# A change to a kernel

A Trainium2 kernel in Tile. Each change is traced through the code before it is run; then its result is given, and at the end why.

## The inputs

From the reference program:

~~~python
D_MODEL = 1024
BATCH = 1
SEQ = 256
DEPTH = 2
DEC_BATCH = 1
DEC_SEQ = 512
PAST_LEN = 128
EPS = 1e-6
NEG_INF = -1e30
Q_BLOCK = 128
CONV_CH = 256
CONV_WIDTH = 31
SGU_CH = 256
SGU_GROUPS = 4
SGU_CHUNK = 128
MLA_HEADS = 4
MLA_Q_RANK = 256
MLA_KV_RANK = 128
MLA_NOPE = 64
MLA_ROPE = 32
MLA_V = 64
MLA_THETA = 10000.0
DIL_GROUPS = ((128, 1), (512, 4), (2048, 16))
N_DIL = 3
DIL_HEADS = 4
DIL_HEAD_DIM = 64
ROPE_THETA = 500000.0
ROPE_DIMS = DIL_HEAD_DIM // 4
N_BRANCH = 4
D_FF = 2816
FFN_CONV_WIDTH = 3
N_A = 2 * CONV_CH
N_B = 2 * SGU_CH
N_C = MLA_Q_RANK + MLA_KV_RANK + MLA_ROPE
N_D = 3 * N_DIL * DIL_HEADS * DIL_HEAD_DIM
N_G = N_BRANCH * D_MODEL
N_IN = N_A + N_B + N_C + N_D + N_G
IN_SPLITS = (N_A, N_A + N_B, N_A + N_B + N_C, N_A + N_B + N_C + N_D)
kernel_name = 'hybrid_gated_encoder'
~~~

The reference program's inputs, by name, type and shape:

~~~text
x_prompt: float32 [1, 256, 1024]
x_sample: float32 [1, 512, 1024]
attn_norm: float32 [2, 1024]
w_in: float32 [2, 1024, 7840]
conv_w: float32 [2, 31, 256]
conv_b: float32 [2, 256]
conv_ln_g: float32 [2, 256]
conv_ln_b: float32 [2, 256]
conv_w_o: float32 [2, 256, 1024]
sgu_ln_g: float32 [2, 256]
sgu_ln_b: float32 [2, 256]
sgu_w_s: float32 [2, 4, 128, 128]
sgu_b_s: float32 [2, 4, 128]
sgu_w_o: float32 [2, 256, 1024]
mla_g_cq: float32 [2, 256]
mla_g_ckv: float32 [2, 128]
mla_w_uq: float32 [2, 256, 384]
mla_w_ukv: float32 [2, 128, 512]
mla_g_qn: float32 [2, 96]
mla_g_kn: float32 [2, 96]
mla_w_o: float32 [2, 256, 1024]
dil_g_qn: float32 [2, 64]
dil_g_kn: float32 [2, 64]
dil_w_o: float32 [2, 256, 1024]
w_out: float32 [2, 1024, 1024]
ffn_norm: float32 [2, 1024]
ffn_w_up: float32 [2, 1024, 5632]
ffn_conv_w: float32 [2, 3, 5632]
ffn_conv_b: float32 [2, 5632]
ffn_w_down: float32 [2, 2816, 1024]
~~~

## The kernel

This version passes the check below. Parts that the changes do not touch are left out, as marked.

~~~python
import math
from contextlib import ExitStack
import numpy as np
import concourse.bass as bass
import concourse.tile as tile
from concourse import mybir
F32 = mybir.dt.float32
F32R = mybir.dt.float32r
I32 = mybir.dt.int32
AF = mybir.ActivationFunctionType
ALU = mybir.AluOpType
AX = mybir.AxisListType
DEPTH = 2
EPS = 1e-6
BIG = 1e30
NS, NP = 512, 256
NT = NS + NP
# ... lines 18 to 24 stand in the diff
HC = {}
def _table(dst, items):
    o = 0
    for name, n in items:
        dst[name] = (o, n)
        o += n
    return o
N_MC = _table(MC, (("conv_w", 62), ("conv_b", 2), ("cln_g", 2), ("cln_b", 2), ("sgu_b", 4), ("gcq", 2), ("gckv", 1), ("mrow", 64), ("drow", 32), ("mcol", 2), ("dcol", 2)))
N_FC = _table(FC, (("an", 8), ("fn", 8), ("fw", 132), ("fb", 44)))
N_HC = _table(HC, (("ident", 128), ("qs", 1), ("m0", 256), ("m2s", 128), ("m1p", 128), ("m2p", 128),
                   ("dc0", 48), ("ds0", 48), ("dc1", 48), ("ds1", 48), ("mc", 96), ("ms", 96)))
N_HK = N_HC - 384
# ... lines 37 to 40 left out
def layer_units(i, l):
    w_in = i["w_in"][l]
    out = []
    def tok(w):
        for k in range(w.shape[0] // 128):
            out.append(w[128 * k:128 * k + 128])
# ... lines 47 to 88 left out
def host_consts():
# ... lines 90 to 104 left out
    dil = np.stack([4 * p, 4 * p + 1, 4 * p + 2, 4 * p + 3, 2 * p, 2 * p + 1], 1)
    for nm, pos in (("0", nat), ("1", dil)):
# ... lines 107 to 147 left out
class Net:
    WB = 11
    RB = 3
    NB = 24
    def __init__(self, ctx, tc, depth, widths, xin, wu, mcd, fcd, mud, hcd, out):
        self.tc, self.nc, self.depth, self.widths = tc, tc.nc, depth, widths
        self.xin, self.wu, self.mcd, self.fcd, self.mud, self.out = xin, wu, mcd, fcd, mud, out
        self.hcd = hcd
        def pool(name, **kw):
            return ctx.enter_context(tc.tile_pool(name=name, bufs=1, **kw))
        self.pc = pool("const")
        self.pw = pool("w")
        self.ph = pool("h")
# ... lines 161 to 163 left out
        self.now = 0.0
        self.fast, self.slow = [], []
        self.ui = self.pi = self.di = 0
        self.live = 0
# ... lines 168 to 170 left out
        self.nrm = {}
# ... lines 172 to 177 left out
    def f(self, name):
        o, n = FC[name]
        return self.fct[:, o:o + n]
    def nm(self, s):
        self.n += 1
        return f"{s}_{self.n}"
    def mm_ps(self):
        return self.pps.tile([128, 1024], F32, tag="mm", name=self.nm("mm"), bufs=2)
    def ps(self, shape=(128, 512)):
        return self.pps.tile(list(shape), F32, tag="ps", name=self.nm("ps"), bufs=4)
    def st(self, n):
        return self.pc.tile([128, n], F32, tag=f"st{(n + 7) // 8}", name=self.nm("st"), bufs=8)
    def b(self, shape=(128, NT), dt=F32):
        return self.ph.tile(list(shape), dt, tag="b", name=self.nm("b"), bufs=self.NB)
    def s(self, n=512):
        return self.pm.tile([128, n], F32, tag="s", name=self.nm("s"), bufs=self.ns)
    def q(self, us):
        self.now += us
        if self.lo_due:
            self.flush_lo()
        self.step(self.now)
    def step(self, t):
        for e in list(self.fast):
            while e[0] <= t:
                try:
                    e[0] = max(e[0], self.now - 2.0) + next(e[1])
                except StopIteration:
                    self.fast.remove(e)
                    break
        if self.slow and self.slow[0][0] <= t:
            e = self.slow[0]
            try:
                e[0] = max(e[0], self.now - 2.0) + next(e[1])
            except StopIteration:
                self.slow.pop(0)
                if self.slow:
                    self.slow[0][0] = self.now
    def go_fast(self, gen, delay=0.0):
        self.fast.append([self.now + delay, gen])
    def go(self, gen):
        e = [self.now, gen]
        self.slow.append(e)
        return e
    def drain(self, e=None):
        while (e in self.slow) if e is not None else (self.slow or self.fast):
# ... lines 223 to 232 stand in the diff
            self.live += 1
            n = self.widths[i % len(self.widths)]
            hi = self.pw.tile([128, n], F32R, tag="whi", name=self.nm("whi"), bufs=self.WB)
            nc.scalar.copy(hi, self.raws[i])
            self.lo_due.append((i, n, hi))
            if len(self.lo_due) > 1:
                self.flush_lo(1)
    def load_raw(self):
        total = self.depth * len(self.widths)
        while self.di < total and self.di < self.pi + self.RB - len(self.lo_due):
            nu = len(self.widths)
            n = self.widths[self.di % nu]
            raw = self.pw.tile([128, n], F32, tag="raw", name=self.nm("raw"), bufs=self.RB)
            self.nc.sync.dma_start(out=raw, in_=self.wu[self.di // nu, self.di % nu, :, 0:n])
            self.raws[self.di] = raw
            self.di += 1
    def flush_lo(self, keep=0):
        nc = self.nc
        while len(self.lo_due) > keep:
            i, n, hi = self.lo_due.pop(0)
            lo = self.pw.tile([128, n], F32R, tag="wlo", name=self.nm("wlo"), bufs=self.WB)
            nc.vector.tensor_sub(lo, self.raws.pop(i), hi.bitcast(F32))
            self.ready[i] = (hi, lo)
            self.load_raw()
    def unit(self):
        if self.ui not in self.ready:
            self.top_up()
            self.flush_lo()
        u = self.ready.pop(self.ui)
        self.ui += 1
        return u
    def release(self):
        self.live -= 1
        self.top_up()
    def split(self, hi, lo, src, scale=1.0):
        nc = self.nc
        if isinstance(scale, float) and scale == 1.0:
            nc.scalar.copy(hi, src)
            nc.vector.tensor_sub(lo, src, hi.bitcast(F32))
        else:
            nc.scalar.activation(hi, src, AF.Identity, scale=scale)
            nc.vector.scalar_tensor_tensor(lo, src, scale, hi.bitcast(F32), op0=ALU.mult, op1=ALU.subtract)
    def fm(self, segs, wts, xs, rel=0):
        nc = self.nc
        K = len(wts)
        us = 3 * sum(c1 - c0 for _, c0, c1 in segs) / 2400.0
        for k in range(K):
            wh, wl = wts[k]
            xh, xl = xs[k]
            for i, (w, x) in enumerate(((wh, xh), (wh, xl), (wl, xh))):
                for ap, c0, c1 in segs:
                    nc.tensor.matmul(ap, w, x[:, c0:c1], start=(k == 0 and i == 0), stop=(k == K - 1 and i == 2))
            if rel and k % rel == rel - 1:
                self.release()
            self.q(us)
    def fm_k(self, units):
# ... lines 289 to 362 stand in the diff
        nc = self.nc
        p = self.ps([128, 2, 128])
        for f in range(2):
            nc.tensor.transpose(p[:, f, :], src[:, 128 * f:128 * f + 128], self.ident)
        for f in range(2):
            self.split(b[f][0][:, 128 * t:128 * t + 128], b[f][1][:, 128 * t:128 * t + 128], p[:, f, :], scale)
    def rope_tables(self, dst, cos, sin, row, n, sc):
# ... lines 370 to 372 left out
        for i, tb in enumerate((cos, sin)):
# ... lines 374 to 377 left out
    def rope(self, r, tab, t, nt, n):
        nc = self.nc
        shp = [128, 2 * nt, 4, 2 * n]
        w = self.pm.tile(shp, F32, tag="rt", name=self.nm("rt"), bufs=1)
# ... lines 382 to 387 left out
    def pipe(self, jobs, w):
        n = len(jobs)
        for i in range(n + 2):
            for group in (((0, 0), (6, 2)), ((1, 0), (3, 1)), ((2, 0), (4, 1), (5, 2))):
                for f, back in group:
                    j = i - back - int(f == 6)
                    if 0 <= j < n:
                        jobs[j][f]()
                yield w / 3.0
        for j in (n - 1,):
# ... lines 398 to 423 stand in the diff
        ms = self.st(12)
        nc.vector.tensor_scalar(ms[:, 0:6], self.css[:, 0:6], 1.0 / 256, EPS, op0=ALU.mult, op1=ALU.add)
        nc.vector.tensor_scalar(ms[:, 6:12], self.css[:, 6:12], 1.0 / 128, EPS, op0=ALU.mult, op1=ALU.add)
        r = self.rsqrt(ms, 12)
        wuq, wuk = self.b(), self.b((128, 512))
        nc.sync.dma_start(out=wuq, in_=self.mud[self.l, :, 0:768])
        nc.sync.dma_start(out=wuk, in_=self.mud[self.l, :, 768:1280])
        tab = self.b((128, 2, 6, 2, 32))
        self.rope_tables(tab, self.h("mc"), self.h("ms"), self.m("mrow"), 16, -(96.0 ** -0.5))
# ... lines 433 to 435 left out
        cT = [self.b() for _ in range(3)]
        gains = (self.m("gcq")[:, 0:1], self.m("gcq")[:, 1:2], self.m("gckv")[:, 0:1])
        for t0, n in SEQS:
            for t in range(t0, t0 + n):
                c = self.cz[t]
# ... lines 441 to 443 left out
            for f in range(3):
                p = self.ps()
                for t in range(n):
                    nc.tensor.transpose(p[:, 128 * t:128 * t + 128], self.cz[t0 + t][:, 128 * f:128 * f + 128],
                                        self.ident)
                nc.scalar.activation(cT[f][:, 128 * t0:128 * (t0 + n)], p[:, 0:128 * n], AF.Identity, scale=gains[f])
                yield 0.7
        v = [self.b((128, 3, 256)) for _ in range(2)]
        qk = []
        held = []
        for t in range(8):
# ... lines 455 to 462 left out
            cols = slice(128 * t, 128 * t + 128)
# ... lines 464 to 472 left out
            ss = self.st(8)
# ... lines 474 to 483 left out
            ms = self.st(8)
# ... lines 485 to 505 left out
        jobs = [self.mla_job(t0, n, t, hh, qkT, v, b) for t0, n in SEQS for t in range(t0, t0 + n) for hh in range(4)]
        yield from self.pipe(jobs, 1.7)
    def mla_job(self, t0, n, t, hh, qkT, v, b):
# ... lines 509 to 527 left out
        def copy():
            e["PT"] = PT = self.s(S)
            pt = e.pop("pt")
            if hh % 2:
                nc.scalar.copy(PT, pt[:, 0:S])
            else:
                nc.vector.tensor_copy(PT, pt[:, 0:S])
            e["r"] = r = self.st(1)
            nc.vector.reciprocal(r, e["l"])
        def value():
            e["po"] = po = self.ps((128, 64))
            PT = e.pop("PT")
            for kb in range(n):
                nc.tensor.matmul(po, PT[:, 128 * kb:128 * kb + 128],
                                 v[(t0 + kb) // 3][:, (t0 + kb) % 3, 64 * hh:64 * hh + 64], start=(kb == 0),
                                 stop=(kb == n - 1))
        def done():
            if hh == 0:
                self.mo = self.pm.tile([128, 256], F32, tag="mo", name=self.nm("mo"), bufs=2)
            nc.vector.tensor_scalar_mul(self.mo[:, 64 * hh:64 * hh + 64], e.pop("po"), e["r"])
            if hh == 3:
                self.go_fast(self.late_bin(b, self.mo, t), 1.0)
        return score, low, expo, turn, copy, value, done
    def late_bin(self, b, o, t, scale=1.0):
        self.to_bin(b, o, t, scale)
        yield 0.0
    def dcols(self, g, t):
        if g == 0:
            return slice(128 * t, 128 * t + 128)
        if t < 4:
            return slice(t, NS, 4)
        return slice(NS + t - 4, NT, 2)
    def dil_proj(self, g):
        nc = self.nc
        us = [self.unit() for _ in range(8)]
        qT = [self.b() for _ in range(2)]
        kT = [self.b() for _ in range(2)]
        for t in range(0, 6, 2):
# ... lines 566 to 590 stand in the diff
        dr = self.st(32)
        nc.vector.tensor_copy(dr, self.m("drow"))
        self.rope_tables(self.dtab[:, 0], self.h("dc0"), self.h("ds0"), self.m("drow"), 8, -0.125)
        self.rope_tables(self.dtab[:, 1], self.h("dc1"), self.h("ds1"), dr, 8, -0.125)
        dcol = self.m("dcol")
        nc.vector.tensor_mul(dcol[:, 0:1], dcol[:, 0:1], self.h("qs")[:, 0:1])
        yield 0.0
    def dil_sum(self, sq, dst):
        self.nc.vector.tensor_reduce(dst, sq.rearrange("p (h d) -> p h d", h=8), axis=AX.X, op=ALU.add)
        yield 0.0
    def dil_norm(self, g, t, ds, ss, qT, kT):
        nc = self.nc
        ms = self.st(16)
        nc.vector.tensor_scalar(ms, ss, 1.0 / 64, EPS, op0=ALU.mult, op1=ALU.add)
        r = self.rsqrt(ms, 16)
        yield 3.0
        ds = [d.rearrange("p (a h d) -> p a h d", a=2, h=4) for d in ds]
        for x in range(2):
            d = ds[x].rearrange("p a h d -> p (a h) d")
            nc.vector.tensor_mul(d, d, r[:, 8 * x:8 * x + 8].unsqueeze(2).broadcast_to([128, 8, 64]))
            self.rope(ds[x][:, :, :, 0:16], self.dtab[:, int(g > 0)], t + x, 1, 8)
            ds[x] = d
        yield 2.5
        dcol = self.m("dcol")
        for x in range(2):
            q = self.ps([128, 4, 128])
            for i in range(4):
                nc.tensor.transpose(q[:, i, :], ds[x][:, 2 * i:2 * i + 2, :], self.ident)
            cols = slice(128 * (t + x), 128 * (t + x) + 128)
            for i in range(2):
                nc.scalar.activation(qT[i][:, cols], q[:, i, :], AF.Identity, scale=dcol[:, 0:1])
                nc.vector.tensor_scalar_mul(kT[i][:, cols], q[:, 2 + i, :], dcol[:, 1:2])
            yield 0.7
    def dil_attn(self, g, qT, kT, v):
# ... lines 625 to 644 left out
        jobs = []
# ... lines 646 to 652 left out
    def dil_job(self, g, si, t0, n, i0, nt, par, qT, kT, v, vs, sh):
        nc = self.nc
        if g == 0:
            lo, hi = max(0, 128 * i0 - 64), min(128 * n, 128 * i0 + 192)
# ... lines 657 to 660 left out
            ts = ((t0 + i0, 128 * t0 + lo),)
        else:
            mk = self.h("m0")[:, 64:192] if (g, si) == (1, 0) else self.h(f"m{g}" + "sp"[si])
            W = 128
            ts = tuple((t, 128 * t) for t in (t0 + i0, t0 + i0 + 1))
# ... lines 666 to 683 left out
        def expo():
            P = e["P"]
            for x in range(nt):
                for y in range(2):
                    nc.scalar.activation(P[:, 2 * x + y, :], P[:, 2 * x + y, :], AF.Exp,
                                         bias=sh["om"][:, x, y, par:par + 1], scale=-1.0,
                                         accum_out=sh["ol"][:, x, y, par:par + 1])
# ... lines 691 to 700 left out
        def copy():
            pt = e.pop("pt")
            e["PT"] = PT = self.s().rearrange("p (a q) -> p a q", a=4)
            if W == 192:
                for z, (a, c, _) in enumerate(blocks):
                    nc.vector.tensor_copy(PT[0:c - a, 2 * z:2 * z + 2, :], pt[0:c - a, 2 * z:2 * z + 2, :])
            else:
                nc.vector.tensor_copy(PT, pt)
        def value():
            PT = e.pop("PT")
            e["po"] = po = self.ps([128, nt, 2, 64])
            for x, (t, _) in enumerate(ts):
                for y in range(2):
                    hc = slice(64 * (2 * y + par), 64 * (2 * y + par) + 64)
# ... lines 715 to 733 left out
    def dil_merge(self):
# ... lines 735 to 745 left out
        for t in range(6):
# ... lines 747 to 750 left out
            mn = self.st(4)
            nc.vector.tensor_tensor(mn, nmx[:, 0, :], nmx[:, 1, :], op=ALU.min)
            nc.vector.tensor_tensor(mn, mn, nmx[:, 2, :], op=ALU.min)
            e = self.st(12)
            e3 = e.rearrange("p (g h) -> p g h", g=3)
            nc.vector.tensor_tensor(e3, mn.unsqueeze(1).broadcast_to([128, 3, 4]), nmx, op=ALU.subtract)
            nc.scalar.activation(e, e, AF.Exp)
            yield 1.0
            el = self.st(12).rearrange("p (g h) -> p g h", g=3)
            nc.vector.tensor_mul(el, e3, sx[:, :, 0:4])
            L = self.st(4)
            nc.vector.tensor_reduce(L, el.rearrange("p g h -> p h g"), axis=AX.X, op=ALU.add)
            rl = self.st(4)
            nc.vector.reciprocal(rl, L)
            w = self.st(12).rearrange("p (g h) -> p g h", g=3)
# ... lines 766 to 775 left out
    def conv_proj(self):
        nc = self.nc
        hc = [self.b() for _ in range(2)]
        for f in range(2):
            pa = self.mm_ps()
# ... lines 781 to 792 stand in the diff
        acc = [self.b() for _ in range(2)]
        w = self.m("conv_w")
        b2 = self.st(6)
        nc.vector.tensor_scalar_mul(b2[:, 0:2], self.m("conv_b"), 2.0)
        nc.vector.tensor_scalar_mul(b2[:, 2:4], self.m("cln_g"), 0.5)
        nc.vector.tensor_scalar_mul(b2[:, 4:6], self.m("cln_b"), 0.5)
        for f in range(2):
            nc.vector.tensor_scalar(acc[f], hc[f], w[:, 31 * f + 15:31 * f + 16], b2[:, f:f + 1],
                                    op0=ALU.mult, op1=ALU.add)
            yield 1.0
            for k in range(31):
# ... lines 804 to 806 left out
                for c0, c1 in ((0, NS), (NS, NT)):
                    o0, o1 = max(c0, c0 - d), min(c1, c1 - d)
                    nc.vector.scalar_tensor_tensor(acc[f][:, o0:o1], hc[f][:, o0 + d:o1 + d],
                                                   w[:, 31 * f + k:31 * f + k + 1], acc[f][:, o0:o1],
                                                   op0=ALU.mult, op1=ALU.add)
                yield 1.3
        mv = self.st(12)
        ct = []
        for t in range(6):
            p = self.ps([128, 2, 128])
# ... lines 817 to 821 left out
            nc.scalar.copy(c.rearrange("p (f q) -> p f q", f=2), p)
# ... lines 823 to 826 left out
            ct.append(c)
        ms = self.st(6)
        nc.vector.tensor_scalar_add(ms, mv.rearrange("p (t a) -> p t a", a=2)[:, :, 1], 4 * EPS)
        r = self.rsqrt(ms, 6)
        yield 1.5
        self.bins[0] = b = self.bin_tiles()
        for t in range(6):
            nc.vector.tensor_scalar(ct[t], ct[t], mv[:, 2 * t:2 * t + 1], r[:, t:t + 1], op0=ALU.subtract,
                                    op1=ALU.mult)
        yield 1.0
        for t0, n in SEQS:
            S = 128 * n
            cols = slice(128 * t0, 128 * (t0 + n))
            for f in range(2):
                p = self.ps()
# ... lines 842 to 844 left out
                nc.scalar.activation(y, p[:, 0:S], AF.Identity, scale=self.m("cln_g")[:, f:f + 1],
                                     bias=self.m("cln_b")[:, f:f + 1])
                th = self.s(S)
                nc.scalar.activation(th, p[:, 0:S], AF.Tanh, scale=b2[:, 2 + f:3 + f], bias=b2[:, 4 + f:5 + f])
                yield 1.5
                nc.vector.scalar_tensor_tensor(y, th, 1.0, y, op0=ALU.add, op1=ALU.mult)
                self.split(b[f][0][:, cols], b[f][1][:, cols], y, 0.5)
                yield 1.0
    def sgu(self):
        us = [self.unit() for _ in range(8)]
        self.bins[1] = b = self.bin_tiles()
# ... lines 856 to 872 stand in the diff
        yield 0.8
        nc.scalar.activation(q, q, AF.Tanh, scale=math.sqrt(2.0 / math.pi))
        yield 0.8
        nc.vector.scalar_tensor_tensor(u, q, 1.0, u, op0=ALU.add, op1=ALU.mult)
        bs = self.st(6)
        nc.vector.bn_stats(bs, u[:, 256:512])
        mv = self.st(2)
        nc.vector.bn_aggr(mv, bs)
        ms = self.st(1)
        nc.vector.tensor_scalar_add(ms, mv[:, 1:2], 4 * EPS)
        r = self.rsqrt(ms, 1)
        yield 1.5
        vv = u[:, 256:512]
        nc.vector.tensor_scalar(vv, vv, mv[:, 0:1], r, op0=ALU.subtract, op1=ALU.mult)
        nc.gpsimd.tensor_mul(vv, vv, self.sln[:, 0:256])
        nc.gpsimd.tensor_add(vv, vv, self.sln[:, 256:512])
        yield 3.0
        ws = self.ws
        po = self.ps([128, 4, 64])
        for g in range(4):
            nc.tensor.matmul(po[:, g, :], ws[:, 128 * g:128 * g + 128], vv[:, 64 * g:64 * g + 64], start=True,
                             stop=True)
        yield 0.5
        y = self.s(256)
        nc.vector.tensor_add(y.rearrange("p (g d) -> p g d", g=4), po,
                             self.m("sgu_b").unsqueeze(2).broadcast_to([128, 4, 64]))
        nc.gpsimd.tensor_mul(y, y, u[:, 0:256])
        yield 2.0
        self.to_bin(b, y, t, 0.5)
        yield 0.0
    def gating(self, bi, first, last):
        nc = self.nc
        b = self.bins[bi]
        for m in range(8):
            p = self.mm_ps()
            us = [self.unit(), self.unit()]
            if m % 2 == 0:
# ... lines 910 to 916 stand in the diff
                    [(wo[0][:, o + 128 * k:o + 128 * k + 128], wo[1][:, o + 128 * k:o + 128 * k + 128])
                     for k in range(2)], b, rel=2 * (m % 2))
            nc.vector.scalar_tensor_tensor(t, t, 1.0, y[:, 0:NT], op0=ALU.add, op1=ALU.mult)
            if first:
                self.acc.append(t)
# ... lines 922 to 924 left out
            if last:
                hi, lo = self.b(dt=F32R), self.b(dt=F32R)
                self.mg.append((hi, lo))
                self.go_fast(self.late_split(hi, lo, a), 2.0)
                self.acc[m] = None
        self.bins[bi] = None
    def late_split(self, hi, lo, a):
        nc = self.nc
        nc.scalar.activation(hi, a, AF.Identity, scale=0.5)
# ... lines 934 to 944 stand in the diff
        self.xs = []
        self.norm_begin()
        src = self.xin if self.l == 0 else self.xsp
        for m in range(8):
            x = self.b()
            nc.sync.dma_start(out=x, in_=src[m])
            self.xs.append(x)
# ... lines 952 to 961 stand in the diff
                    p = self.ps()
                else:
                    if i % 4 == 0:
# ... lines 965 to 974 stand in the diff
        n = c1 - c0
        nc.vector.scalar_tensor_tensor(u[:, c0 + 1:c1], z[:, 0:n - 1], w[:, 3 * col:3 * col + 1], u[:, c0 + 1:c1],
                                       op0=ALU.mult, op1=ALU.add)
        nc.vector.scalar_tensor_tensor(u[:, c0:c1 - 1], z[:, 1:n], w[:, 3 * col + 2:3 * col + 3], u[:, c0:c1 - 1],
                                       op0=ALU.mult, op1=ALU.add)
    def ffn_mid(self, u, z, col):
        self.nc.scalar.activation(u, z, AF.Identity, scale=self.f("fw")[:, 3 * col + 1:3 * col + 2],
                                  bias=self.f("fb")[:, col:col + 1])
    def ffn_half(self, col):
# ... lines 984 to 989 stand in the diff
        return u
    def ffn_first(self, cols):
# ... lines 992 to 1001 stand in the diff
    def ffn_glu(self, a, b, hi, lo):
        nc = self.nc
        t = self.s(NT)
        nc.scalar.activation(t, a, AF.Tanh, scale=0.5)
        yield 1.2
        nc.vector.scalar_tensor_tensor(t, t, 1.0, a, op0=ALU.add, op1=ALU.mult)
        nc.gpsimd.tensor_mul(t, t, b)
        yield 3.0
        nc.scalar.activation(hi, t, AF.Identity, scale=0.5)
        yield 1.2
        nc.vector.scalar_tensor_tensor(lo, t, 0.5, hi.bitcast(F32), op0=ALU.mult, op1=ALU.subtract)
        yield 0.0
    def ffn(self):
# ... lines 1015 to 1017 left out
        for si, step in enumerate(FF_ORDER):
            j0, n = FF_GROUPS[int(step[1])]
            if step[0] == "u":
                for j in range(j0, j0 + n):
# ... lines 1022 to 1024 left out
                        a, b = self.ffn_half(j), self.ffn_half(NFF + j)
                    gs[j] = self.b(dt=F32R), self.b(dt=F32R)
                    self.go_fast(self.ffn_glu(a, b, *gs[j]), 0.5)
                continue
            last = si == len(FF_ORDER) - 1
            xs = [gs.pop(j) for j in range(j0, j0 + n)]
# ... lines 1031 to 1045 stand in the diff
                    self.fm(self.full(p), us, xs_, rel)
                    nc.vector.tensor_add(x, x, p[:, 0:NT])
# ... lines 1048 to 1054 stand in the diff
        return fct
    def run(self):
        nc, tc = self.nc, self.tc
        self.xsp = self.pd.tile([8, 128, NT], F32, tag="xsp", name="xsp", bufs=1)
        self.hc = self.pc.tile([128, N_HK], F32, tag="hc", name="hc")
        self.ident = self.h("ident")
        self.ones = self.pc.tile([128, 128], F32, tag="ones", name="ones")
        self.mhalf = self.pc.tile([128, 16], F32, tag="mhalf", name="mhalf")
        nc.vector.memset(self.ones, 1.0)
# ... lines 1064 to 1111 stand in the diff
        nc, pm = self.nc, self.pm
        self.mct = pm.tile([128, N_MC], F32, tag="mc", name=self.nm("mc"))
        nc.sync.dma_start(out=self.mct, in_=self.mcd[self.l])
        self.do = self.pd.tile([3, NT, 264], F32, tag="do", name=self.nm("do"), bufs=2)
        self.rc = self.b((128, 384))
        nc.sync.dma_start(out=self.rc, in_=self.hcd[:, N_HK:N_HC])
        self.dtab = pm.tile([128, 2, 2, 6, 2, 16], F32, tag="dtab", name=self.nm("dtab"))
# ... lines 1119 to 1122 left out
        self.go_fast(self.dil_tables(), 14.0)
        hc = self.conv_proj()
# ... lines 1125 to 1130 left out
        ea = self.go(self.conv_post(hc))
        del hc, t
# ... lines 1133 to 1141 left out
def build(tc, depth, widths, xin, wu, mcd, fcd, mud, hcd, out):
# ... lines 1143 to 1146 left out
def pack(inputs, depth=DEPTH):
    i = {k: np.asarray(v) for k, v in inputs.items()}
    x = np.concatenate([i["x_sample"][0], i["x_prompt"][0]], axis=0)
    xin = np.ascontiguousarray(x.T).reshape(8, 128, NT)
    us = [layer_units(i, l) for l in range(depth)]
# ... lines 1152 to 1176 left out
~~~

## The check

Each version is built for the chip and then run in the instruction-level simulator with its race detector on. The run must end, and the outputs must be finite and agree with the reference within bounds. A version can fail by a data race, a semaphore race, a deadlock, NaN or inf, wrong values, a read of memory that it has not written, or a refusal by the build. The simulator fills memory that was never written with NaN and refuses most reads of bytes that still belong to an earlier tile. Tile gives a tile its slot at its first write; tiles of one tag take their slots in the order in which the code first writes them, while other ready work may be reordered; a deadlock over slots is found when the kernel is built.

## Change 1, to the kernel above

~~~diff
--- before.py
+++ after.py
@@ -18,7 +18,7 @@
 SEQS = ((0, 4), (4, 2))
 GATE_ORDER = (2, 1, 3, 0)
 NFF = 22
-FF_GROUPS = ((0, 4), (4, 4), (8, 4), (12, 4), (16, 4), (20, 2))
+FF_GROUPS = ((0, 2), (2, 4), (6, 4), (10, 4), (14, 4), (18, 4))
 FF_ORDER = ("u0", "u1", "d0", "u2", "d1", "u3", "d2", "u4", "d3", "u5", "d4", "d5")
 MC = {}
 FC = {}
@@ -223,10 +223,10 @@
             t = min([x[0] for x in self.fast] + [x[0] for x in self.slow[:1]])
             self.now = max(self.now, t)
             self.step(self.now)
-    def top_up(self):
+    def top_up(self, n=WB):
         nc = self.nc
         total = self.depth * len(self.widths)
-        while self.pi < total and self.live < self.WB:
+        while self.pi < total and self.live < n:
             self.load_raw()
             i = self.pi
             self.pi += 1
@@ -289,74 +289,98 @@
         return [(u[0][:, 128 * k:128 * k + 128], u[1][:, 128 * k:128 * k + 128]) for u in units for k in range(4)]
     def full(self, p):
         return ((p[:, 0:NS], 0, NS), (p[:, NS:NT], NS, NT))
-    def tm(self, ap, cols, wts, rel=0):
+    def tm(self, outs, wts, rel=0):
         nc = self.nc
         n = wts[0][0].shape[-1]
         for k in range(8):
             hh, hl = self.hs[k]
             wh, wl = wts[k]
-            for i, (x, w) in enumerate(((hh, wh), (hh, wl), (hl, wh))):
-                nc.tensor.matmul(ap, x[:, cols], w, start=(k == 0 and i == 0), stop=(k == 7 and i == 2))
+            for ap, cols in outs:
+                for i, (x, w) in enumerate(((hh, wh), (hh, wl), (hl, wh))):
+                    nc.tensor.matmul(ap, x[:, cols], w, start=(k == 0 and i == 0), stop=(k == 7 and i == 2))
             if rel and k % rel == rel - 1:
                 self.release()
-            self.q(3 * n / 2400.0)
+            self.q(3 * n * len(outs) / 2400.0)
     def rsqrt(self, ms, n):
         r = self.st(n)
         self.nc.gpsimd.tensor_tensor(r, ms, self.mhalf[:, 0:n], op=ALU.pow)
         return r
     def norm_begin(self):
         t = self.pc.tile([128, NT], F32, tag="ssq", name=self.nm("ssq"))
-        self.ssq = {0: t[:, 0:NS], NS: t[:, NS:NT]}
-    def norm_add(self, k, x, c0, c1):
-        nc = self.nc
+        self.ssq = t
+        self.rbc = t
+        self.rt = {0: self.pc.tile([128, 8], F32, tag="rt0", name=self.nm("rt0"), bufs=2),
+                   NS: self.pc.tile([128, 4], F32, tag="rt1", name=self.nm("rt1"), bufs=2)}
+        self.xg = {0: [], NS: []}
+        self.hs = [(self.ph.tile([128, NT], F32R, tag="hh", name=self.nm("hh"), bufs=8),
+                    self.ph.tile([128, NT], F32R, tag="hl", name=self.nm("hl"), bufs=8)) for _ in range(8)]
+    def x_gen(self, k, x, g, c0, c1):
+        nc = self.nc
+        hi, lo = (t[:, c0:c1] for t in self.hs[k])
+        nc.scalar.activation(hi, x[:, c0:c1], AF.Identity, scale=g[:, k:k + 1])
         if k == 0:
-            nc.scalar.activation(self.ssq[c0], x[:, c0:c1], AF.Square)
+            nc.scalar.activation(self.ssq[:, c0:c1], x[:, c0:c1], AF.Square)
         else:
             t = self.s(c1 - c0)
             nc.scalar.activation(t, x[:, c0:c1], AF.Square)
-            nc.vector.tensor_add(self.ssq[c0], self.ssq[c0], t)
-    def norm_tiles(self):
-        self.hs = [(self.ph.tile([128, NT], F32R, tag="hh", name=self.nm("hh"), bufs=8),
-                    self.ph.tile([128, NT], F32R, tag="hl", name=self.nm("hl"), bufs=8)) for _ in range(8)]
-    def norm_gen(self, xs, g, c0, c1):
-        nc = self.nc
-        n = (c1 - c0) // 128
+        yield 0.9
+        nc.vector.scalar_tensor_tensor(lo, x[:, c0:c1], g[:, k:k + 1], hi.bitcast(F32), op0=ALU.mult,
+                                       op1=ALU.subtract)
+        if k:
+            nc.gpsimd.tensor_add(self.ssq[:, c0:c1], self.ssq[:, c0:c1], t)
+    def x_in(self, k, x, g, c0, c1):
+        e = [self.now, self.x_gen(k, x, g, c0, c1)]
+        self.xg[c0].append(e)
+        e[0] += next(e[1])
+        self.fast.append(e)
+    def run_out(self, e, n=None):
+        if any(x is e for x in self.fast):
+            for _ in e[1]:
+                if n is not None and e[2] >= n:
+                    return
+            self.fast = [x for x in self.fast if x is not e]
+    def x_done(self, c0):
+        for e in self.xg[c0]:
+            self.run_out(e)
+        self.xg[c0] = []
+    def norm_gen(self, c0, dil, e):
+        nc = self.nc
+        n = 4 if c0 == 0 else 2
+        self.x_done(c0)
+        cols = [slice(c0 + 128 * t, c0 + 128 * t + 128) for t in range(n)]
+        if dil:
+            cols += [slice(c0 + t, c0 + 128 * n, n) for t in range(n)]
         stp = self.ps()
-        for t in range(n):
-            nc.tensor.matmul(stp[:, t:t + 1], self.ssq[c0][:, 128 * t:128 * t + 128], self.ones[:, 0:1],
-                             start=True, stop=True)
-        ms = self.st(n)
-        nc.vector.tensor_scalar(ms, stp[:, 0:n], 1.0 / 1024, EPS, op0=ALU.mult, op1=ALU.add)
-        r = self.rsqrt(ms, n)
-        yield 1.5
-        dg = self.s(c1 - c0)
+        for i, c in enumerate(cols):
+            nc.tensor.matmul(stp[:, i:i + 1], self.ssq[:, c], self.ones[:, 0:1], start=True, stop=True)
+        w = len(cols)
+        ms = self.st(w)
+        nc.vector.tensor_scalar(ms, stp[:, 0:w], 1.0 / 1024, EPS, op0=ALU.mult, op1=ALU.add)
+        r = self.rt[c0]
+        nc.gpsimd.tensor_tensor(r[:, 0:w], ms, self.mhalf[:, 0:w], op=ALU.pow)
+        e[2] = 1
+        yield 5.5
+        dg = self.s(128 * n)
         for t in range(n):
             nc.vector.tensor_scalar_mul(dg[:, 128 * t:128 * t + 128], self.ident, r[:, t:t + 1])
+        yield 1.0
+        bc = self.ps()
+        nc.tensor.matmul(bc[:, 0:128 * n], self.ones, dg, start=True, stop=True)
         yield 0.5
-        bc = self.ps()
-        nc.tensor.matmul(bc[:, 0:c1 - c0], self.ones, dg, start=True, stop=True)
-        yield 0.3
-        prev = None
-        for k in range(8):
-            t = self.s(c1 - c0)
-            nc.vector.scalar_tensor_tensor(t, xs[k][:, c0:c1], g[:, k:k + 1], bc[:, 0:c1 - c0],
-                                           op0=ALU.mult, op1=ALU.mult)
-            hi, lo = self.hs[k][0][:, c0:c1], self.hs[k][1][:, c0:c1]
-            nc.scalar.copy(hi, t)
-            if prev:
-                prev[0].tensor_sub(prev[1], prev[2], prev[3].bitcast(F32))
-            prev = (nc.gpsimd if k in (1, 3, 5) else nc.vector, lo, t, hi)
-            yield 0.5
-        prev[0].tensor_sub(prev[1], prev[2], prev[3].bitcast(F32))
-    def norm(self, xs, g, c0, delay=0.0):
-        self.nrm[c0] = [self.now + delay, self.norm_gen(xs, g, c0, NS if c0 == 0 else NT)]
-        self.fast.append(self.nrm[c0])
-    def finish(self, c0):
-        e = self.nrm.pop(c0, None)
-        if e and any(x is e for x in self.fast):
-            for _ in e[1]:
-                pass
-            self.fast = [x for x in self.fast if x is not e]
+        nc.scalar.copy(self.rbc[:, c0:c0 + 128 * n], bc[:, 0:128 * n])
+    def norm(self, c0, dil, delay):
+        e = [self.now + delay, None, 0]
+        e[1] = self.norm_gen(c0, dil, e)
+        self.nrm[c0] = e
+        self.fast.append(e)
+    def finish(self, c0, n=None):
+        e = self.nrm.get(c0)
+        if e and not (n is not None and e[2] >= n):
+            self.run_out(e, n)
+    def r_of(self, g, t):
+        r, n, i = (self.rt[0], 4, t) if t < 4 else (self.rt[NS], 2, t - 4)
+        i += n * int(g > 0)
+        return r[:, i:i + 1]
     def bin_tiles(self):
         return [(self.b(dt=F32R), self.b(dt=F32R)) for _ in range(2)]
     def to_bin(self, b, src, t, scale=1.0):
@@ -398,26 +422,28 @@
             jobs[j][6]()
     def mla_proj(self):
         nc = self.nc
-        self.finish(0)
         us = [self.unit() for _ in range(8)]
         self.cz = []
         self.css = self.st(12)
         self.kr = self.st(6)
-        for t in range(6):
-            if t == 4:
-                self.finish(NS)
-                self.xs = None
-            if t % 2 == 0:
+        for ts in ((0, 1, 2, 3), (4, 5)) if self.l == 0 else ((0, 1), (2, 3), (4, 5)):
+            c0 = NS * int(ts[0] == 4)
+            self.x_done(c0)
+            if len(ts) == 4:
+                ps = [self.ps() for _ in ts]
+            else:
                 pp = self.mm_ps()
-            p = pp[:, 512 * (t % 2):512 * (t % 2) + 512]
-            self.tm(p[:, 0:416], slice(128 * t, 128 * t + 128), us, rel=int(t == 5))
-            c = self.b((128, 416))
-            nc.scalar.copy(c, p[:, 0:416])
-            j = self.s(256)
-            nc.scalar.activation(j, c[:, 0:256], AF.Square, accum_out=self.css[:, t:t + 1])
-            nc.scalar.activation(j[:, 0:128], c[:, 256:384], AF.Square, accum_out=self.css[:, 6 + t:7 + t])
-            nc.scalar.activation(j[:, 128:160], c[:, 384:416], AF.Square, accum_out=self.kr[:, t:t + 1])
-            self.cz.append(c)
+                ps = [pp[:, 0:512], pp[:, 512:1024]]
+            self.tm([(p[:, 0:416], slice(128 * t, 128 * t + 128)) for t, p in zip(ts, ps)], us, rel=int(ts[-1] == 5))
+            self.finish(c0, 1)
+            for t, p in zip(ts, ps):
+                c = self.b((128, 416))
+                nc.scalar.activation(c, p[:, 0:416], AF.Identity, scale=self.r_of(0, t))
+                j = self.s(256)
+                nc.scalar.activation(j, c[:, 0:256], AF.Square, accum_out=self.css[:, t:t + 1])
+                nc.scalar.activation(j[:, 0:128], c[:, 256:384], AF.Square, accum_out=self.css[:, 6 + t:7 + t])
+                nc.scalar.activation(j[:, 128:160], c[:, 384:416], AF.Square, accum_out=self.kr[:, t:t + 1])
+                self.cz.append(c)
     def mla(self):
         nc = self.nc
         yield 1.0
@@ -566,25 +592,26 @@
             p = self.mm_ps()
             ss = self.st(16)
             ds = []
+            zs = [p[:, 0:512], p[:, 512:1024]]
+            self.tm([(zs[x], self.dcols(g, t + x)) for x in range(2)], us, rel=int(t == 4))
             for x in range(2):
-                z = p[:, 512 * x:512 * x + 512]
-                self.tm(z, self.dcols(g, t + x), us, rel=int(t + x == 5))
+                r = self.r_of(g, t + x)
                 sq = self.s()
-                nc.scalar.activation(sq, z, AF.Square)
+                nc.scalar.activation(sq, zs[x], AF.Square, scale=r)
                 d = self.b((128, 512))
-                nc.scalar.copy(d, z)
+                nc.scalar.activation(d, zs[x], AF.Identity, scale=r)
                 ds.append(d)
-                self.go_fast(self.dil_sum(sq, ss[:, 8 * x:8 * x + 8]), 0.8)
-            self.go_fast(self.dil_norm(g, t, ds, ss, qT, kT), 1.0)
+                self.go_fast(self.dil_sum(sq, ss[:, 8 * x:8 * x + 8]), 0.8 + 0.6 * x)
+            self.go_fast(self.dil_norm(g, t, ds, ss, qT, kT), 2.0)
         us = [self.unit() for _ in range(4)]
         wts = [(u[0][:, 256 * k:256 * k + 256], u[1][:, 256 * k:256 * k + 256]) for u in us for k in range(2)]
         v = [self.b((128, 3, 256)) for _ in range(2)]
-        for t in range(6):
-            if t % 3 == 0:
-                pp = self.mm_ps()
-            p = pp[:, 256 * (t % 3):256 * (t % 3) + 256]
-            self.tm(p, self.dcols(g, t), wts, rel=2 * int(t == 5))
-            nc.scalar.copy(v[t // 3][:, t % 3, :], p)
+        for t in range(0, 6, 2):
+            p = self.mm_ps()
+            self.tm([(p[:, 512 * x:512 * x + 256], self.dcols(g, t + x)) for x in range(2)], wts, rel=2 * int(t == 4))
+            for x in range(2):
+                nc.scalar.activation(v[(t + x) // 3][:, (t + x) % 3, :], p[:, 512 * x:512 * x + 256], AF.Identity,
+                                     scale=self.r_of(g, t + x))
         return qT, kT, v
     def dil_tables(self):
         nc = self.nc
@@ -781,12 +808,16 @@
             self.fm(self.full(pa), self.fm_k([self.unit(), self.unit()]), self.hs, rel=4)
             pg = self.mm_ps()
             self.fm(self.full(pg), self.fm_k([self.unit(), self.unit()]), self.hs, rel=4)
+            self.finish(0)
+            self.finish(NS)
             t = self.b()
-            nc.scalar.activation(t, pg[:, 0:NT], AF.Tanh, scale=0.5)
+            nc.vector.tensor_mul(t, pg[:, 0:NT], self.rbc)
+            nc.scalar.activation(t, t, AF.Tanh, scale=0.5)
             self.go_fast(self.conv_glu(hc[f], t, pa), 1.2)
         return hc
     def conv_glu(self, hc, t, pa):
         self.nc.vector.scalar_tensor_tensor(hc, t, 1.0, pa[:, 0:NT], op0=ALU.add, op1=ALU.mult)
+        self.nc.gpsimd.tensor_mul(hc, hc, self.rbc)
         yield 0.0
     def conv_post(self, hc):
         nc = self.nc
@@ -856,17 +887,18 @@
         self.sln, self.ws = self.b((128, 512)), self.b((128, 512))
         self.nc.sync.dma_start(out=self.sln, in_=self.mud[self.l, :, 1280:1792])
         self.nc.sync.dma_start(out=self.ws, in_=self.mud[self.l, :, 1792:2304])
-        for t in range(6):
-            if t % 2 == 0:
-                pp = self.mm_ps()
-            p = pp[:, 512 * (t % 2):512 * (t % 2) + 512]
-            self.tm(p, slice(128 * t, 128 * t + 128), us, rel=int(t == 5))
-            self.go_fast(self.sgu_tile(t, p, b))
+        for t in range(0, 6, 2):
+            p = self.mm_ps()
+            self.tm([(p[:, 512 * x:512 * x + 512], slice(128 * (t + x), 128 * (t + x) + 128)) for x in range(2)], us,
+                    rel=int(t == 4))
+            for x in range(2):
+                self.go_fast(self.sgu_tile(t + x, p[:, 512 * x:512 * x + 512], b), 2.0 * x)
     def sgu_tile(self, t, p, b):
         nc = self.nc
         q, u = self.s(), self.b((128, 512))
-        nc.scalar.activation(q, p, AF.Square)
-        nc.scalar.copy(u, p)
+        r = self.r_of(0, t)
+        nc.scalar.activation(q, p, AF.Square, scale=r)
+        nc.scalar.activation(u, p, AF.Identity, scale=r)
         yield 0.8
         nc.vector.tensor_scalar(q, q, 0.044715, 1.0, op0=ALU.mult, op1=ALU.add)
         nc.vector.tensor_mul(q, q, u)
@@ -910,7 +942,8 @@
                 wo = self.unit()
             self.fm(self.full(p), self.fm_k(us), self.hs, rel=4)
             t = self.b()
-            nc.scalar.activation(t, p[:, 0:NT], AF.Tanh, scale=0.5)
+            nc.vector.tensor_mul(t, p[:, 0:NT], self.rbc)
+            nc.scalar.activation(t, t, AF.Tanh, scale=0.5)
             y = self.mm_ps()
             o = 256 * (m % 2)
             self.fm(self.full(y),
@@ -934,11 +967,11 @@
         yield 1.2
         nc.vector.scalar_tensor_tensor(lo, a, 0.5, hi.bitcast(F32), op0=ALU.mult, op1=ALU.subtract)
         yield 0.0
-    def x_update(self, ps, xt, m, c0, c1):
-        self.nc.vector.tensor_add(xt[:, c0:c1], xt[:, c0:c1], ps)
+    def x_update(self, ps, x, m, g, c0, c1):
+        self.nc.vector.tensor_add(x[:, c0:c1], x[:, c0:c1], ps)
         for a, b in ((0, NS), (NS, NT)):
             if c0 <= a and b <= c1:
-                self.norm_add(m, xt, a, b)
+                self.x_in(m, x, g, a, b)
     LAG = 5
     def proj_out(self):
         nc = self.nc
@@ -952,10 +985,10 @@
         for m in range(8 - self.LAG):
             p = self.mm_ps()
             self.fm(self.full(p), self.fm_k([self.unit(), self.unit()]), self.mg, rel=4)
-            self.x_update(p[:, 0:NT], self.xs[m], m, 0, NT)
+            self.x_update(p[:, 0:NT], self.xs[m], m, self.f("fn"), 0, NT)
         jobs = [(m, self.fm_k([self.unit(), self.unit()]), self.mg, self.xs[m], 4) for m in range(8 - self.LAG, 8)]
-        self.lagged(jobs)
-    def lagged(self, jobs, fin=None):
+        self.lagged(jobs, self.f("fn"), False)
+    def lagged(self, jobs, g, dil, fin=None):
         for c0, c1 in ((0, NS), (NS, NT)):
             for i, (m, us, xs, x, rel) in enumerate(jobs):
                 if c0 == 0:
@@ -965,10 +998,10 @@
                         pp = self.mm_ps()
                     p = pp[:, 256 * (i % 4):256 * (i % 4) + 256]
                 self.fm(((p[:, 0:c1 - c0], c0, c1),), us, xs, rel if c0 else 0)
-                self.x_update(p[:, 0:c1 - c0], x, m, c0, c1)
+                self.x_update(p[:, 0:c1 - c0], x, m, g, c0, c1)
                 if fin:
                     fin(m, x, c0, c1)
-            self.finish_cols(c0)
+            self.norm(c0, dil, 4.5)
     def ffn_conv(self, u, z, col, c0, c1):
         nc = self.nc
         w = self.f("fw")
@@ -984,6 +1017,7 @@
         u = self.s(NT)
         p = self.mm_ps()
         self.fm(self.full(p), self.fm_k([self.unit(), self.unit()]), self.hs, 4)
+        self.nc.vector.tensor_mul(p[:, 0:NT], p[:, 0:NT], self.rbc)
         self.ffn_mid(u, p[:, 0:NT], col)
         for c0, c1 in ((0, NS), (NS, NT)):
             self.ffn_conv(u, p[:, c0:c1], col, c0, c1)
@@ -992,10 +1026,12 @@
         wts = [self.fm_k([self.unit(), self.unit()]) for _ in cols]
         us = [self.s(NT) for _ in cols]
         for c0, c1 in ((0, NS), (NS, NT)):
-            self.finish(c0)
+            self.x_done(c0)
             for col, w, u in zip(cols, wts, us):
                 z = self.ps()
                 self.fm(((z[:, 0:c1 - c0], c0, c1),), w, self.hs, 4 * int(c0 > 0))
+                self.finish(c0)
+                self.nc.vector.tensor_mul(z[:, 0:c1 - c0], z[:, 0:c1 - c0], self.rbc[:, c0:c1])
                 self.ffn_mid(u[:, c0:c1], z[:, 0:c1 - c0], col)
                 self.ffn_conv(u, z, col, c0, c1)
         return us
@@ -1031,15 +1067,16 @@
             if not last:
                 for m in range(8):
                     p = self.mm_ps()
-                    self.fm(self.full(p), self.fm_k([self.unit()]), xs, 4)
+                    o = n * (m % (4 // n))
+                    if o == 0:
+                        us = self.fm_k([self.unit()])
+                    self.fm(self.full(p), us[o:o + n], xs, n * int(o + n == 4))
                     nc.vector.tensor_add(self.xs[m], self.xs[m], p[:, 0:NT])
                 continue
             self.drain()
             jobs = []
             for m in range(8):
-                if m % 2 == 0:
-                    us = self.fm_k([self.unit()])
-                jobs.append((m, us[2 * (m % 2):2 * (m % 2) + 2], xs, self.xs[m], 2 * (m % 2)))
+                jobs.append((m, self.fm_k([self.unit()]), xs, self.xs[m], 4))
             if last_l:
                 for m, us, xs_, x, rel in jobs:
                     p = self.mm_ps()
@@ -1048,7 +1085,7 @@
                     nc.sync.dma_start(out=self.out[m], in_=x)
             else:
                 self.norm_begin()
-                self.lagged(jobs, lambda m, x, c0, c1: nc.sync.dma_start(out=self.xsp[m, :, c0:c1], in_=x[:, c0:c1]))
+                self.lagged(jobs, self.nan, True, lambda m, x, c0, c1: nc.sync.dma_start(out=self.xsp[m, :, c0:c1], in_=x[:, c0:c1]))
     def load_fc(self, l):
         fct = self.pc.tile([128, N_FC], F32, tag="fc", name=self.nm("fc"), bufs=2)
         self.nc.sync.dma_start(out=fct, in_=self.fcd[l])
@@ -1064,48 +1101,36 @@
         nc.vector.memset(self.mhalf, -0.5)
         with tc.tile_pool(name="first", bufs=1) as pm:
             self.pm, self.ns = pm, 4
+            self.fct = self.load_fc(0)
             self.norm_begin()
-            self.xs = []
-            self.xs = [self.b() for _ in range(8)]
+            xs = [self.b() for _ in range(8)]
             for c0, c1 in ((0, NS), (NS, NT)):
                 for k in range(8):
-                    nc.sync.dma_start(out=self.xs[k][:, c0:c1], in_=self.xin[k, :, c0:c1])
-                if c0 == 0:
-                    self.fct = self.load_fc(0)
-                    nc.sync.dma_start(out=self.hc[:, 0:128], in_=self.hcd[:, 0:128])
-                    self.load_raw()
-            nc.sync.dma_start(out=self.hc[:, 128:N_HK], in_=self.hcd[:, 128:N_HK])
-            self.norm_tiles()
+                    nc.scalar.dma_start(out=xs[k][:, c0:c1], in_=self.xin[k, :, c0:c1])
             for c0, c1 in ((0, NS), (NS, NT)):
                 for k in range(8):
-                    self.norm_add(k, self.xs[k], c0, c1)
-                self.norm(self.xs, self.f("an"), c0, 5.0 * int(c0 > 0))
-                if c0 == 0:
-                    self.finish(c0)
-                    self.top_up()
-                    self.flush_lo()
+                    if c0 == 0:
+                        self.top_up(k + 1)
+                        self.flush_lo()
+                    self.x_in(k, xs[k], self.f("an"), c0, c1)
+                    if c0 == 0 and k == 3:
+                        nc.sync.dma_start(out=self.hc[:, 0:128], in_=self.hcd[:, 0:128])
+                    self.x_done(c0)
+                self.norm(c0, True, 30.0)
+            nc.sync.dma_start(out=self.hc[:, 128:N_HK], in_=self.hcd[:, 128:N_HK])
         for l in range(self.depth):
             self.l = l
             nfct = self.load_fc(l + 1) if l + 1 < self.depth else None
             with tc.tile_pool(name=f"mix{l}", bufs=1) as pm:
                 self.pm, self.ns = pm, 7
                 self.mixer()
-                def fin(c0):
-                    if c0 == 0:
-                        self.norm_tiles()
-                    self.norm(self.xs, self.f("fn"), c0, 5.0 * int(c0 > 0))
-                self.finish_cols = fin
                 self.proj_out()
                 self.mg = None
-                self.finish(0)
             with tc.tile_pool(name=f"ffn{l}", bufs=1) as pm:
                 self.pm, self.ns = pm, 7
-                def fin2(c0):
-                    if c0 == 0:
-                        self.norm_tiles()
+                if nfct is not None:
                     o, n = FC["an"]
-                    self.norm(self.xs, nfct[:, o:o + n], c0, 5.0 * int(c0 > 0))
-                self.finish_cols = fin2
+                    self.nan = nfct[:, o:o + n]
                 self.ffn()
             self.fct = nfct
     def mixer(self):
~~~

### Trace

1. The hunks in order.
- FF_GROUPS becomes (0,2),(2,4),(6,4),(10,4),(14,4),(18,4).
- `top_up` gains a limit `n=WB`.
- `tm` takes a list of outputs and loops over them inside each k.
- `norm_begin` makes one tile serving as `ssq` and `rbc`, `rt0`/`rt1` (bufs 2) and the `hh`/`hl` tiles. `x_gen`, `x_in`, `run_out` and `x_done` are new. `norm_gen` now computes only r and its broadcast.
- `mla_proj` uses four `ps` tiles for token tiles 0 to 3 when `l == 0`, and scales by `r_of` on the way out.
- `dil_proj`, the v projection, `conv_proj`, `sgu` and `gating` apply r or `rbc` to PSUM results.
- `x_update`, `lagged` and the FFN paths pass gains and apply `rbc`; the down projection slices its weights by n.
- `run` reorders the first loads and drops the `finish_cols` closures.

2. `top_up(k + 1)` with `flush_lo()` in the first block. At k = 0, live goes 0 to 1: three raws are loaded, one hi is written, and `flush_lo` writes its lo. At k = 3 live is 4, and at k = 7 it is 8. `mla_proj` then takes eight units, all in `ready`. `WB` as a default argument is evaluated in the class body after `WB = 11`. Eight of eleven slots are held, which fits.

3. Can a generator be removed from `self.fast` while `step` walks its copy, so that `remove` fails? `x_done` inside `norm_gen` rebinds `self.fast`. The x generators of that c0 were appended before the norm entry, so the copy has already passed them, and the norm entry stays in the rebuilt list. The question closes on that order.

4. Is `ssq` overwritten by `rbc` before it is read? The statistics matmuls read `self.ssq[:, c]`, and the final `nc.scalar.copy(self.rbc[...])` writes the same tile later in the program. Tile orders that write after the reads. The columns of c0 = 0 and c0 = NS are separate.

5. New operands. `nc.vector.tensor_mul(t, pg[:, 0:NT], self.rbc)` has one PSUM input and one SBUF input. The in-place `z` multiply in the FFN writes fp32 to PSUM with one PSUM input, which the Trainium skill's PSUM page allows for VectorE. `gpsimd.tensor_add` on `ssq` and `gpsimd.tensor_mul(hc, hc, self.rbc)` touch SBUF only. These accesses are legal.

6. Down projection slices. For n = 2, `o = 2 * (m % 2)`: m = 0 loads a unit with o = 0, m = 1 has o = 2 and releases by `n * int(o + n == 4)` = 2, which after two k is one release. For n = 4, o is always 0 and each m takes one unit and releases it at k = 3. The last group now has n = 4, and each job has its own unit. The left-out `layer_units` must pack accordingly; its lines are not printed, so nothing rests on it.

7. PSUM slots in `mla_proj` at l = 0. `ps()` has tag `ps` with bufs=4, and `mm_ps` has two slots of 1024 fp32. The first trip has ts = (0,1,2,3), so `ps = [self.ps() for _ in ts]` makes four tiles. `tm` writes all four at k = 0, since `for ap, cols in outs` is inside the k loop. All four slots are thereby taken, and each stays open until k = 7.

8. When is the statistics tile of `norm_gen(0)` first written? Its line is `stp = self.ps()`, the same tag. The entry was queued by `self.norm(c0, True, 30.0)` with `self.now` still 0.0: the first block has no call to `q` or `drain`, since `x_in`, `x_done`, `top_up` and `flush_lo` do not advance `now`. Its due time is therefore 30.0. `tm` advances by 3 * 416 * 4 / 2400 = 2.08 per k, or 16.64 over eight k. That is below 30.0, so no `step` inside `tm` starts the generator. An earlier start would need clock advance or a drain in the four mixer lines left out; no printed line shows one.

9. After `tm`, `self.finish(c0, 1)` finds e[2] = 0 and runs the generator to its first yield. `x_done(0)` does nothing more. Then `nc.tensor.matmul(stp[:, i:i + 1], ...)` is the first write of a fifth `ps` tile. It must have the slot of the first of the four.

10. Can that first slot be released before `stp` is written? The only reader of `ps[0]` is `nc.scalar.activation(c, p[:, 0:416], AF.Identity, scale=self.r_of(0, t))`, traced after `finish`. For t = 0, `r_of` returns `self.rt[0][:, 0:1]`. Its writer is `nc.gpsimd.tensor_tensor(r[:, 0:w], ms, ...)`, where `ms` comes from `nc.vector.tensor_scalar(ms, stp[:, 0:w], ...)`. So the release of `ps[0]` needs the activation, the activation needs r, r needs `stp`, and `stp` needs the release of a `ps` slot. The other three tiles have readers of the same kind, with r columns 1, 2 and 3 written by the same instruction.

11. Could other work break the ring? Reordering cannot put `stp` first, since tiles of one tag are first written in code order and the four product tiles precede it. No earlier `ps` tile exists in the first block. The `mm` slots are another tag and do not help. The ring is closed.

12. For comparison, at l = 1 the pairs use `mm_ps`, so `stp` has `ps` slots of its own, and the same happens for (4, 5) at l = 0. In `ffn_first`, each trip takes one `z` per column, and `finish` runs after the first, with three `ps` slots beside it: `stp` and `bc` fit. The ring is confined to the first trip at l = 0.

13. Weighing. The slot cycle among `ps[0..3]`, `stp`, `rt[0]` and the activation is met in the first projection of the first layer, on any schedule that keeps code order of first writes, and is found when the kernel is built. Nothing else traced fails before it. The forecast is a deadlock; the remaining doubt is the left-out mixer lines.

Verdict before the run: it deadlocks (chance of passing: 5 in 100).

### Result

The version deadlocked.

~~~text
DeadlockException: Deadlock detected!
Tile whi_63_193 (needed by I-194, InstTensorCopy from kernel.py::236) is waiting for a slot of tag 'whi' of pool 'w' (bufs=11); all of that tag's slots are held by whi_32_131, whi_33_133, whi_36_139, whi_39_145, whi_42_151, whi_45_157, whi_48_163, whi_51_169, whi_54_175, whi_57_181, whi_60_187.
Tile raw_68_203 (needed by I-204, InstDMACopy from kernel.py::246) is waiting for a slot of tag 'raw' of pool 'w' (bufs=3); all of that tag's slots are held by raw_59_185, raw_62_191, raw_65_197.
If the tiles on a line above must be live at the same time, raise bufs= for their tag or give some of them another tag.
  line 1197, in kernel: with tile.TileContext(nc) as tc:
~~~

## Trying a fix

The message names `whi_32` to `whi_60` as holders of all 11 `whi` slots, with `whi_63` waiting; `raw_68` waits on 3 held `raw` slots. Step 2 missed why. `top_up(self, n=WB)` takes its limit as `n`, but the loop assigns `n = self.widths[i % len(self.widths)]`. After one pass of `top_up(1)`, `self.live < n` compares with a tile width, so copies run past 11 before any matmul can release one. `whi_33` following `whi_32` directly shows this: one pass would give `wlo_33` next. The limit needs its own name. The message does not show the `ps` ring of steps 7 to 10, but the printed lines still hold it; two `mm` tiles for the four products leave `ps` to `stp`, keeping the four-tile trip.

~~~diff
--- before.py
+++ after.py
@@ -224,8 +224,8 @@
             self.now = max(self.now, t)
             self.step(self.now)
-    def top_up(self, n=WB):
+    def top_up(self, limit=WB):
         nc = self.nc
         total = self.depth * len(self.widths)
-        while self.pi < total and self.live < n:
+        while self.pi < total and self.live < limit:
             self.load_raw()
             i = self.pi
@@ -431,5 +431,6 @@
             self.x_done(c0)
             if len(ts) == 4:
-                ps = [self.ps() for _ in ts]
+                pa, pb = self.mm_ps(), self.mm_ps()
+                ps = [pa[:, 0:512], pa[:, 512:1024], pb[:, 0:512], pb[:, 512:1024]]
             else:
                 pp = self.mm_ps()
~~~

The first block now stops at eight live units, and later calls at 11. The four products fill both `mm` slots, one bank each, while `stp` has a `ps` slot, so r no longer waits for its own readers. The pair (4, 5) waits for the first `mm` tile, whose readers need only that r. Remaining risks are the left-out mixer lines and packing of the new groups, and generators that cross a pool's end. Chance of passing: 77 in 100.

The patched version passed the check.

The run bears out the patch as a whole (not run on a chip). The rename cures the overwritten limit. Moving the four products to `mm` was not tested alone, so the `ps` ring stays unproven: "the printed lines still hold it" says too much, since the place where `mla_proj` is called is left out. The four-tile trip is kept; what goes is a free `mm` slot for (4, 5), which now waits for the first pair's readers.

## Why change 1 failed

The rule comes from the code: a `while` tests its bound again on every pass, so a bound held in a local name lasts only until the body assigns that name. Before the change the test read `self.live < self.WB`, an attribute that the body's own `n` could not touch; the same assignment of a width was then harmless. As a parameter, the bound shares the body's scope.

On a chip. The build stops while the instructions are being ordered, so no program exists and nothing reaches a chip.

On a chip. The build stops while the instructions are being ordered, so no program exists and nothing reaches a chip.

The trace in hindsight. The trace reached the outcome by a cause that the message does not bear out: steps 7 to 11 decided it on tag `ps`.

Step 2 is false: "At k = 0, live goes 0 to 1", "At k = 3 live is 4, and at k = 7 it is 8" and "Eight of eleven slots are held, which fits". Step 13's "Nothing else traced fails before it" falls with it.

The ring follows from the printed lines only if nothing left out starts the statistics before the four products, as steps 8 and 13 allow. It was not shown alone in any run. The patched version does not have it, because the four products no longer hold the `ps` slots that `stp` needs.

To carry over. When a `while` loop's bound is held in a local name, such as a parameter, check every assignment in the loop body for the same name before counting slots by the bound.
